# A change to a kernel

A Trainium2 kernel in Tile. Each change is traced through the code before it is run; then its result is given, and at the end why.

## The inputs

From the reference program:

~~~python
D_MODEL = 1024
BATCH = 1
SEQ = 512
DEPTH = 1
MIX_W = D_MODEL
ATT_HEADS = 8
QK_NOPE = 64
QK_ROPE = 32
V_HEAD = 64
ATT_W = ATT_HEADS * V_HEAD
Q_RANK = D_MODEL // 2
KV_RANK = D_MODEL // 4
ROPE_THETA = 10000.0
Q_BLOCK = 128
CONV_CH = MIX_W - ATT_W
CONV_GROUPS = 8
CONV_K = 31
IN_W = Q_RANK + KV_RANK + QK_ROPE + 2 * CONV_CH
PEER_HEADS = 8
PEER_NKEYS = 128
PEER_EXPERTS = PEER_NKEYS * PEER_NKEYS
PEER_TOPK = 16
PEER_DK = 128
PEER_DK_HALF = PEER_DK // 2
PEER_BLOCK = 128
PLE_DIM = 256
EPS = 1e-6
kernel_name = "hymba_mla_conformer_peer_layer"
_drawn_inputs = setup_inputs
def setup_inputs(seed: int = 0) -> dict:
    key = jax.random.key(seed)
    ks = jax.random.split(key, 32)
    f = jnp.float32
    def nrm(k, shape, scale):
        return jax.random.normal(k, shape, f) * scale
    def gain(k, shape):
        return 1.0 + 0.02 * jax.random.normal(k, shape, f)
    L = DEPTH
    x = jax.random.normal(ks[0], (BATCH, SEQ, D_MODEL), f)
    p = jax.random.normal(ks[1], (DEPTH, BATCH, SEQ, PLE_DIM), f)
    offs = jax.random.randint(ks[2], (BATCH, 1), 0, 1024, dtype=jnp.int32)
    positions = offs + jnp.arange(SEQ, dtype=jnp.int32)[None, :]
    return {
        "x": x,
        "p": p,
        "positions": positions,
        "attn_norm": gain(ks[3], (L, D_MODEL)),
        "w_in": nrm(ks[4], (L, D_MODEL, IN_W), D_MODEL ** -0.5),
        "q_norm": gain(ks[5], (L, Q_RANK)),
        "w_uq": nrm(ks[6], (L, Q_RANK, ATT_HEADS * (QK_NOPE + QK_ROPE)), Q_RANK ** -0.5),
        "kv_norm": gain(ks[7], (L, KV_RANK)),
        "w_ukv": nrm(ks[8], (L, KV_RANK, ATT_HEADS * (QK_NOPE + V_HEAD)), KV_RANK ** -0.5),
        "conv_w": nrm(ks[9], (L, CONV_K, CONV_CH), CONV_K ** -0.5),
        "conv_b": nrm(ks[10], (L, CONV_CH), 0.02),
        "conv_ln_g": gain(ks[11], (L, CONV_CH)),
        "conv_ln_b": nrm(ks[12], (L, CONV_CH), 0.02),
        "attn_out_norm": gain(ks[13], (L, ATT_W)),
        "conv_out_norm": gain(ks[14], (L, CONV_CH)),
        "w_out": nrm(ks[15], (L, MIX_W, D_MODEL), MIX_W ** -0.5),
        "ffn_norm": gain(ks[16], (L, D_MODEL)),
        "peer_wq": nrm(ks[17], (L, D_MODEL, PEER_HEADS * PEER_DK), D_MODEL ** -0.5),
        "peer_keys": nrm(ks[18], (L, PEER_HEADS, 2, PEER_NKEYS, PEER_DK_HALF), PEER_DK_HALF ** -0.5),
        "peer_u": nrm(ks[19], (L, PEER_EXPERTS, D_MODEL), D_MODEL ** -0.5),
        "peer_v": nrm(ks[20], (L, PEER_EXPERTS, D_MODEL), (PEER_HEADS ** -0.5)),
        "pl_norm": gain(ks[21], (L, D_MODEL)),
        "pl_gate_w": nrm(ks[22], (L, D_MODEL, D_MODEL), D_MODEL ** -0.5),
        "pl_gate_b": nrm(ks[23], (L, D_MODEL), 0.02),
        "pl_proj": nrm(ks[24], (L, PLE_DIM, D_MODEL), PLE_DIM ** -0.5),
        "final_norm": gain(ks[25], (D_MODEL,)),
    }
def setup_inputs(seed=0):
    import zlib
    import numpy as np
    out = dict(_drawn_inputs(seed))
    spreads = {}
    factors = {'q_norm': 3.568,
     'kv_norm': 2.769,
     'conv_ln_g': 8.748,
     'conv_ln_b': 9.706,
     'attn_out_norm': 11.121,
     'conv_out_norm': 11.647,
     'ffn_norm': 10.704,
     'pl_norm': 64.0,
     'pl_gate_b': 64.0,
     'final_norm': 7.875}
    for name, (base, spread) in spreads.items():
        noise = np.random.default_rng([zlib.crc32(name.encode()), seed]).standard_normal(out[name].shape)
        drawn = base * np.exp(spread * noise) if base else spread * noise
        out[name] = __import__('jax').numpy.asarray(drawn.astype(out[name].dtype))
    for name, factor in factors.items():
        out[name] = (out[name] * factor).astype(out[name].dtype)
    return out
~~~

## The kernel

This version passes the check below. Parts that the changes do not touch are left out, as marked.

~~~python
import math
from contextlib import ExitStack
import concourse.bass as bass
import concourse.tile as tile
from concourse import mybir
from concourse.masks import make_identity
from concourse._compat import with_exitstack
F32 = mybir.dt.float32
F32R = mybir.dt.float32r
BF16 = mybir.dt.bfloat16
F16 = mybir.dt.float16
I32 = mybir.dt.int32
U32 = mybir.dt.uint32
AF = mybir.ActivationFunctionType
ALU = mybir.AluOpType
AX = mybir.AxisListType
PSUM = bass.MemoryType.PSUM
DRAM = bass.MemoryType.DRAM
P = 128
T = 512
NT = T // P
D = 1024
KD = D // P
QR = 512
KVR = 256
RP = 32
CC = 512
INW = QR + KVR + RP + 2 * CC
NH = 8
DN = 64
DV = 64
DQ = DN + RP
CK = 31
NK = 128
TOPK = 16
NSL = NH * TOPK
PLE = 256
EPS = 1e-6
NCAND = 80
TD = 3 * P
TCH = 16
NTC = TD // TCH
GCH = 8
RING = 17
AHEAD = 2
RBUF = 3
WBUF = 4
EARLY = 66
SPILL = EARLY - 15
GSC = 32768.0
OCH = 8
OG_ACT = 2
GBUF = 4
G_EARLY = 40
G_FROM = 20
N_ROUTE = 231
CONV_PE = (1,)
TAPS = (5, 2, 5, 3)
FILL = (1.5, 1.5, 1.5, 1.5)
LAG_T = 2
LAG_V = 3
LN_AT = 20
W_PAIR = 4.3
W_SOLO = 1.9
FREQS = [1.0, 0.5623413324356079, 0.3162277638912201, 0.17782793939113617,
         0.10000000149011612, 0.05623413249850273, 0.03162277489900589,
         0.017782794311642647, 0.009999999776482582, 0.005623413249850273,
         0.003162277629598975, 0.0017782794311642647, 0.0010000000474974513,
         0.000562341301701963, 0.0003162277571391314, 0.00017782794020604342]
TWO_PI = [6.28125, 0.00193023681640625, 5.066394805908203e-06, 3.968374517882012e-09]
INV_2PI = 0.15915493667125702
HALF_PI = 1.5707963705062866
MAGIC = 12582912.0
PI_LIM = 3.1415925
PV = {"attn_norm": (0, 8), "q_norm": (8, 4), "kv_norm": (12, 2), "conv_w": (14, 124),
      "conv_b": (138, 4), "mix_norm": (142, 8), "ffn_norm": (150, 8), "pl_norm": (158, 8)}
NPV = 166
@with_exitstack
def hymba_layer(ctx, tc, x, xT, p_t, pos, pvec, conv_ln_g, conv_ln_b, w_in, w_uq, w_ukv, w_out,
                ffn_norm, peer_wq, keys_t, u_tab, u_t, v_tab, gate_w, gate_b, proj_w, final_norm, out):
    nc = tc.nc
    const = ctx.enter_context(tc.tile_pool(name="const", bufs=1))
    stat = ctx.enter_context(tc.tile_pool(name="stat", bufs=4))
    identf = const.tile([P, P], F32, name="identf")
    make_identity(nc, identf)
    identb = const.tile([P, P], BF16, name="identb")
    nc.vector.tensor_copy(identb, identf)
    maskb = const.tile([P, P], BF16, name="maskb")
    nc.gpsimd.memset(maskb, 0.0)
    nc.gpsimd.affine_select(out=maskb, in_=maskb, pattern=[[-1, P]], compare_op=ALU.is_ge,
                            fill=-1e30, base=0, channel_multiplier=1)
    mhalf = const.tile([P, 1], F32, name="mhalf")
    nc.vector.memset(mhalf, -0.5)
    pv = const.tile([P, NPV], F32, name="pv")
    nc.sync.dma_start(pv, pvec)
    pos_i = const.tile([P, NT], I32, name="pos_i")
    nc.sync.dma_start(pos_i, pos)
    def gain(name, k):
        o, n = PV[name]
        return pv[:, o + k:o + k + 1]
    def rsqrt_mean(ss, n, name):
        v = stat.tile([P, 1], F32, name=name + "_v", tag="rs_v")
        nc.vector.tensor_scalar(v, ss, 1.0 / n, EPS, op0=ALU.mult, op1=ALU.add)
        r = stat.tile([P, 1], F32, name=name + "_r", tag=name)
        nc.gpsimd.tensor_tensor(r, v, mhalf, op=ALU.pow)
        return r
    def sumsq(src, width, junk_pool, name):
        ss = stat.tile([P, 1], F32, name=name, tag="ss")
        junk = junk_pool.tile([P, D], BF16, name="junk", tag="junk", bufs=1)
        nc.scalar.activation(junk[:, :width], src, AF.Square, accum_out=ss)
        return ss
    def split_hi(hi, src, g=None):
        if g is None:
            nc.scalar.activation(hi, src, AF.Copy)
        else:
            nc.scalar.activation(hi, src, AF.Copy, scale=g)
    def split_lo(lo, src, hi, g=None):
        nc.vector.scalar_tensor_tensor(lo, src, 1.0 if g is None else g, hi.bitcast(F32),
                                       op0=ALU.mult, op1=ALU.subtract)
    def split(hi, lo, src, g=None):
        split_hi(hi, src, g)
        split_lo(lo, src, hi, g)
    def mm3(ps, lh, ll, rh, rl, first, last):
        nc.tensor.matmul(ps, lh, rh, start=first, stop=False)
        nc.tensor.matmul(ps, lh, rl, start=False, stop=False)
        nc.tensor.matmul(ps, ll, rh, start=False, stop=last)
    mixp = ctx.enter_context(tc.tile_pool(name="mixp", bufs=1))
    wst = ctx.enter_context(tc.tile_pool(name="wst", bufs=RBUF))
    def rows(w, k, c0, c1):
        return w[k * P:(k + 2) * P, c0:c1].rearrange("(i p) n -> p i n", p=P)
    def wpair(srcs, n, gains):
        r = wst.tile([P, 2, 512], F32, name="wr2", tag="wr")
        hi = wst.tile([P, 2, 512], F32R, name="wh2", tag="wh", bufs=WBUF)
        lo = wst.tile([P, 2, 512], F32R, name="wl2", tag="wl", bufs=WBUF)
        o = 0
        for src in srcs:
            w = src.shape[-1]
            nc.sync.dma_start(r[:, :, o:o + w], src)
            o += w
        if gains is None:
            split(hi[:, :, :n], lo[:, :, :n], r[:, :, :n])
        else:
            for i in range(2):
                split(hi[:, i, :n], lo[:, i, :n], r[:, i, :n], gains[i])
        return hi, lo
    dram = ctx.enter_context(tc.tile_pool(name="dram", bufs=1, space=DRAM))
    ppd = dram.tile([NT, P, D], F32, name="ppd")
    hd = dram.tile([NT, P, D], F32, name="hd")
    xd = dram.tile([P, D], F32, name="xd")
    with ExitStack() as fs:
        psp = fs.enter_context(tc.tile_pool(name="psp", bufs=7, space=PSUM))
        psc = fs.enter_context(tc.tile_pool(name="psc", bufs=1, space=PSUM))
        tmp = fs.enter_context(tc.tile_pool(name="tmp", bufs=2))
        mid = fs.enter_context(tc.tile_pool(name="mid", bufs=1))
        def bank():
            return psp.tile([P, 512], F32, name="bank", tag="bank")
        def bank4():
            return bank().rearrange("p (a b) -> p a b", a=4)
        xh = mid.tile([P, KD, T], F32R, name="xh", tag="xh")
        xl = mid.tile([P, KD, T], F32R, name="xl", tag="xl")
        rx = []
        def load_x(k):
            r = wst.tile([P, 2, 512], F32, name="xraw", tag="wr")
            nc.sync.dma_start(r, rows(xT, k, 0, T))
            for i in range(2):
                split(xh[:, k + i], xl[:, k + i], r[:, i])
        def x_stats(t):
            xr = wst.tile([P, D], F32, name="xr", tag="wr")
            nc.sync.dma_start(xr, x[t * P:(t + 1) * P, :])
            rx.append(rsqrt_mean(sumsq(xr, D, tmp, f"ssx{t}"), D, f"rx{t}"))
        waiting = []
        def flush():
            while waiting:
                waiting.pop(0)()
        def project(w, spans, gname, consume, before=None, after=None):
            n = sum(b - a for a, b in spans)
# ... lines 177 to 189 left out
            for t in range(NT):
                waiting.append(consume(t, ps[t][:, :n]))
        sin_t = mid.tile([P, NT, 16], F32, name="sin_t")
        cos_t = mid.tile([P, NT, 16], F32, name="cos_t")
        def rotary_tables():
            pos_f = mid.tile([P, NT], F32, name="pos_f")
            nc.vector.tensor_copy(pos_f, pos_i)
            ang = mid.tile([P, NT, 16], F32, name="ang")
            for i in range(16):
                nc.vector.tensor_scalar(ang[:, :, i], pos_f, FREQS[i], None, op0=ALU.mult)
            for dst, shift in ((sin_t, 0.0), (cos_t, 0.25)):
                kt = mid.tile([P, NT, 16], F32, name="kt")
# ... lines 202 to 204 left out
                red = mid.tile([P, NT, 16], F32, name="red")
# ... lines 206 to 213 left out
        yT = mid.tile([P, 4, CK - 1 + T], F32, name="yT")
        nc.vector.memset(yT[:, :, :CK - 1], 0.0)
        def use_glu(half):
            def use(t, ps):
                y = tmp.tile([P, 256], F32, name="y", tag="y", bufs=4)
                nc.scalar.activation(y, ps[:, 256:], AF.Sigmoid, scale=rx[t])
                nc.vector.scalar_tensor_tensor(y, ps[:, :256], rx[t], y, op0=ALU.mult, op1=ALU.mult)
                def turn():
                    pt = bank4()
                    for c in range(2):
                        nc.tensor.transpose(pt[:, c], y[:, c * P:(c + 1) * P], identf)
                    nc.scalar.activation(yT[:, 2 * half:2 * half + 2, CK - 1 + t * P:CK - 1 + (t + 1) * P],
                                         pt[:, :2], AF.Copy)
                return turn
            return use
        cacc = mid.tile([P, 4, T], F32, name="cacc")
        def tap(c, j):
            o = PV["conv_w"][0] + c * CK + j
            return pv[:, o:o + 1]
        def conv_dve():
            for pair in ((2, 3), (0, 1)):
                for j in range(CK):
                    for c in pair:
                        if c in CONV_PE:
                            continue
                        if j == 0:
                            nc.vector.tensor_scalar(cacc[:, c], yT[:, c, 0:T], tap(c, 0), gain("conv_b", c),
                                                    op0=ALU.mult, op1=ALU.add)
                        else:
                            nc.vector.scalar_tensor_tensor(cacc[:, c], yT[:, c, j:j + T], tap(c, j), cacc[:, c],
                                                           op0=ALU.mult, op1=ALU.add)
                        yield
        def conv_pe():
            for c in CONV_PE:
                yh = mid.tile([P, CK - 1 + T], F32R, name="yh", tag="yh")
                yl = mid.tile([P, CK - 1 + T], F32R, name="yl", tag="yl")
                split(yh, yl, yT[:, c])
                ps = psc.tile([P, T], F32, name="cps", tag="cps")
                for j in range(CK):
                    dh = tmp.tile([P, P], F32R, name="dh", tag="dh", bufs=3)
                    dl = tmp.tile([P, P], F32R, name="dl", tag="dl", bufs=3)
# ... lines 255 to 259 left out
        def taps(n):
            for _ in range(n):
                next(conv, None)
        kpe = mid.tile([P, NT, RP], F32, name="kpe")
        rq, rkv = {}, {}
        lath = mixp.tile([P, KD, T], F32R, name="lath", tag="mixh")
        latl = mixp.tile([P, KD, T], F32R, name="latl", tag="mixl")
        def use_kv(t, ps):
            kvf = tmp.tile([P, KVR], F32, name="kvf", tag="y", bufs=4)
            nc.scalar.activation(kvf, ps[:, :KVR], AF.Copy, scale=rx[t])
            nc.vector.tensor_scalar(kpe[:, t], ps[:, KVR:], rx[t], None, op0=ALU.mult)
            def turn():
                rkv[t] = rsqrt_mean(sumsq(kvf, KVR, tmp, "sskv"), KVR, f"rkv{t}")
                pt = bank4()
                for c in range(2):
                    nc.tensor.transpose(pt[:, c], kvf[:, c * P:(c + 1) * P], identf)
                split(lath[:, 4:6, t * P:(t + 1) * P], latl[:, 4:6, t * P:(t + 1) * P], pt[:, :2])
            return turn
        def use_q(t, ps):
            qf = tmp.tile([P, QR], F32, name="qf", tag="f512", bufs=4)
            nc.scalar.activation(qf, ps, AF.Copy, scale=rx[t])
            def turn():
                rq[t] = rsqrt_mean(sumsq(qf, QR, tmp, "ssq"), QR, f"rq{t}")
                pt = bank4()
                for c in range(4):
                    nc.tensor.transpose(pt[:, c], qf[:, c * P:(c + 1) * P], identf)
                split(lath[:, 0:4, t * P:(t + 1) * P], latl[:, 0:4, t * P:(t + 1) * P], pt)
            return turn
        A0 = QR + KVR + RP
        def glu_spans(half):
            c0 = A0 + half * 256
            return [(c0, c0 + 256), (c0 + CC, c0 + CC + 256)]
        project(w_in, glu_spans(1), "attn_norm", use_glu(1), before=load_x, after=lambda k: x_stats(k // 2))
        rotary_tables()
        project(w_in, glu_spans(0), "attn_norm", use_glu(0), after=lambda k: taps(TAPS[0]))
        project(w_in, [(QR, QR + KVR + RP)], "attn_norm", use_kv, after=lambda k: taps(TAPS[1]))
        project(w_in, [(0, QR)], "attn_norm", use_q, after=lambda k: taps(TAPS[2]))
        def rotate(dst, src, scale, t, heads):
            if scale is None:
                s = src
            else:
                s = tmp.tile([P, NH, RP], F32, name="rsrc", tag="rsrc")
# ... lines 302 to 305 left out
            m = tmp.tile([P, NH, 16], F32, name="rm", tag="rm")
            m = m[:, :heads]
            m2 = tmp.tile([P, NH, 16], F32, name="rm2", tag="rm2")
# ... lines 309 to 316 left out
        def tr_heads(src, h0, dst, t):
            pt = bank4()
            for j in range(4):
                nc.tensor.transpose(pt[:DQ, j], src[:, j], identf)
            nc.scalar.activation(dst[:DQ, h0:h0 + 4, t * P:(t + 1) * P], pt[:DQ], AF.Copy)
        kT = mid.tile([P, NH, T], F32, name="kT", tag="xh")
        vhl = mid.tile([P, NT, NH, 2, DV], F32R, name="vhl")
        kro = mid.tile([P, NT, RP], F32, name="kro")
        for t in range(NT):
            rotate(kro[:, t:t + 1], kpe[:, t:t + 1], None, t, 1)
        qT = mid.tile([P, NH, T], F32, name="qT", tag="xl")
        def use_ukv(c, t, ps):
            kf = tmp.tile([P, 4, DQ], F32, name="kf", tag="kf")
            nc.vector.tensor_copy(kf[:, :, DN:], kro[:, t:t + 1].to_broadcast([P, 4, RP]))
            pr = ps.rearrange("p (h d) -> p h d", h=4)
            nc.scalar.activation(kf[:, :, :DN], pr[:, :, :DN], AF.Copy, scale=rkv[t])
            vh = vhl[:, t, c * 4:c * 4 + 4, 0]
            nc.scalar.activation(vh, pr[:, :, DN:], AF.Copy, scale=rkv[t])
            nc.vector.scalar_tensor_tensor(vhl[:, t, c * 4:c * 4 + 4, 1], pr[:, :, DN:], rkv[t],
                                           vh.bitcast(F32), op0=ALU.mult, op1=ALU.subtract)
            return lambda: tr_heads(kf, c * 4, kT, t)
        def use_uq(c, t, ps):
            qs = tmp.tile([P, 4, DQ], F32, name="qs", tag="kf")
            pr = ps.rearrange("p (h d) -> p h d", h=4)
            nc.scalar.activation(qs[:, :, :DN], pr[:, :, :DN], AF.Copy, scale=rq[t])
            rotate(qs[:, :, DN:], pr[:, :, DN:], rq[t], t, 4)
            return lambda: tr_heads(qs, c * 4, qT, t)
        made = set()
        def units(c):
            for kind, w, kn, n, gname, ko, use in (("kv", w_ukv, 2, 512, "kv_norm", 4, use_ukv),
# ... lines 347 to 349 left out
                for t in range(NT):
# ... lines 351 to 357 left out
                    waiting.extend((turn, lambda key=(kind, c, t): made.add(key)))
                    if t == NT - 1 and kind == "q":
                        flush()
                    yield kn * n * 3 / 2400
        scale = DQ ** -0.5
        def tr_split(src, hi, lo, t):
            pt = bank4()
            for c in range(4):
                nc.tensor.transpose(pt[:, c], src[:, c * P:(c + 1) * P], identf)
            split(hi[:, :, t * P:(t + 1) * P], lo[:, :, t * P:(t + 1) * P], pt)
        lng = mid.tile([P, CC], F32, name="lng")
        lnb = mid.tile([P, CC], F32, name="lnb")
        nc.sync.dma_start(lng, conv_ln_g.partition_broadcast(P))
        nc.sync.dma_start(lnb, conv_ln_b.partition_broadcast(P))
        def conv_branch(t):
# ... lines 373 to 376 left out
            bs = stat.tile([P, 6], F32, name="bs", tag="bs")
            nc.vector.bn_stats(bs, cf)
            ba = stat.tile([P, 2], F32, name="ba", tag="ba")
            nc.vector.bn_aggr(ba, bs)
            rl = rsqrt_mean(ba[:, 1:2], 1, "rl")
            yield
            cn = tmp.tile([P, CC], F32, name="cn", tag="cn", bufs=3)
            nc.vector.tensor_scalar(cn, cf, ba[:, 0:1], rl, op0=ALU.subtract, op1=ALU.mult)
            nc.vector.tensor_tensor(cn, cn, lng, op=ALU.mult)
            nc.vector.tensor_tensor(cn, cn, lnb, op=ALU.add)
            th = tmp.tile([P, CC], F32, name="th", tag="junk", bufs=1)
            nc.scalar.activation(th, cn, AF.Tanh, scale=0.5)
            yield
            nc.vector.scalar_tensor_tensor(cn, th, 1.0, cn, op0=ALU.add, op1=ALU.mult)
            rc = rsqrt_mean(sumsq(cn, CC, tmp, "ssc"), 4 * CC, "rc")
            yield
            nc.vector.tensor_scalar(cn, cn, rc, 0.5, op0=ALU.mult, op1=ALU.mult)
            yield
            yield cn
        atts = {}
        def att_scores(t, h):
            nk = (t + 1) * P
            sp = bank()
            nc.tensor.matmul(sp[:, :nk], qT[:DQ, h, t * P:(t + 1) * P], kT[:DQ, h, :nk], start=True, stop=False)
            nc.tensor.matmul(sp[:, t * P:nk], identb, maskb, start=False, stop=True)
            mx = stat.tile([P, 1], F32, name="mx", tag="mx")
            nc.vector.tensor_reduce(mx, sp[:, :nk], axis=AX.X, op=ALU.max)
            nc.vector.tensor_scalar(mx, mx, -scale, None, op0=ALU.mult)
            pr = tmp.tile([P, 512], F32, name="prob", tag="f512", bufs=4)
            sm = stat.tile([P, 1], F32, name="sm", tag="sm")
            nc.scalar.activation(pr[:, :nk], sp[:, :nk], AF.Exp, bias=mx, scale=scale, accum_out=sm)
            rs = stat.tile([P, 1], F32, name="rs", tag="rs", bufs=6)
            nc.vector.reciprocal(rs, sm)
            return pr, rs
        def att_transpose(t, h, pr):
            pt = bank4()
            for j in range(t + 1):
                nc.tensor.transpose(pt[:, j], pr[:, j * P:(j + 1) * P], identf)
            ph = tmp.tile([P, 4, P], F32R, name="ph", tag="ph", bufs=3)
            pl = tmp.tile([P, 4, P], F32R, name="pl", tag="pl", bufs=3)
            split(ph[:, :t + 1], pl[:, :t + 1], pt[:, :t + 1])
            return ph, pl
        def att_values(t, h, ph, pl, rs):
            if t not in atts:
                atts[t] = tmp.tile([P, NH, DV], F32, name="att", tag="att", bufs=4)
            att = atts[t]
            av = bank()[:, :2 * DV].rearrange("p (a d) -> p a d", a=2)
            for j in range(t + 1):
                nc.tensor.matmul(av.rearrange("p a d -> p (a d)"), ph[:, j],
                                 vhl[:, j, h].rearrange("p a d -> p (a d)"), start=j == 0, stop=False)
                nc.tensor.matmul(av[:, 0], pl[:, j], vhl[:, j, h, 0], start=False, stop=j == t)
            nc.scalar.activation(att[:, h], av[:, 0], AF.Copy, scale=rs)
            nc.vector.scalar_tensor_tensor(att[:, h], av[:, 1], rs, att[:, h], op0=ALU.mult, op1=ALU.add)
            if h == NH - 1:
                af = att.rearrange("p h d -> p (h d)")
                ra = rsqrt_mean(sumsq(af, CC, tmp, "ssa"), CC, "ra")
                nc.vector.tensor_scalar(af, af, ra, None, op0=ALU.mult)
        def embedding():
            pth, ptl = wpair([rows(p_t, 0, 0, T)], T, None)
            for n in range(2):
                hi, lo = wpair([rows(proj_w, 0, n * 512, n * 512 + 512)], 512, None)
                for t in range(NT):
                    ps = bank()
                    for k in range(2):
                        mm3(ps, pth[:, k, t * P:(t + 1) * P], ptl[:, k, t * P:(t + 1) * P], hi[:, k], lo[:, k],
                            k == 0, k == 1)
                    po = tmp.tile([P, 512], F32, name="po", tag="cn", bufs=3)
                    nc.scalar.activation(po, ps, AF.Copy)
                    nc.sync.dma_start(ppd[t, :, n * 512:n * 512 + 512], po)
                    yield 1.28
        def filler():
            yield from units(0)
            yield from units(1)
            yield from conv_pe()
            made.add("conv")
            yield from embedding()
        fill = filler()
        items = [(t, h) for c in range(2) for t in range(NT) for h in range(c * 4, c * 4 + 4)]
        n_it = len(items)
        soft, tran = {}, {}
        branch = [(t, conv_branch(t)) for t in range(NT)]
        credit = 0.0
        def out_weights(k2, n):
            return wpair([rows(w_out, k2, n * 512, n * 512 + 512)], 512, [gain("mix_norm", k2), gain("mix_norm", k2 + 1)])
        def out_mm(ps, t, k, w, first, last):
            mm3(ps, mixh[:, k, t * P:(t + 1) * P], mixl[:, k, t * P:(t + 1) * P], w[0][:, k % 2], w[1][:, k % 2],
                first, last)
        first_half = []
        def out_half():
            first_half.extend(bank() for _ in range(NT))
            for k2 in (4, 6, 0, 2):
                if k2 == 0:
                    yield
                w = out_weights(k2, 0)
                for k in (k2, k2 + 1):
                    for t in range(NT):
                        out_mm(first_half[t], t, k, w, k == 4, k == 3)
                    if k2 >= 4:
                        yield
        out_first = out_half()
        def norm_step():
            if not branch:
                return False
            cn = next(branch[0][1])
            if cn is not None:
                tr_split(cn, mixh[:, 4:8], mixl[:, 4:8], branch.pop(0)[0])
            return True
        for s in range(n_it + 7):
            if s < n_it:
                t, h = items[s]
                while ("q", h // 4, t) not in made:
                    next(fill)
                soft[s] = att_scores(t, h)
            if 0 <= s - LAG_T < n_it:
                tran[s - LAG_T] = att_transpose(*items[s - LAG_T], soft[s - LAG_T][0])
            credit += FILL[items[s][0]] if s < n_it else 0.0
            while credit > 0:
                w = next(fill, None)
                if w is None:
                    break
                credit -= w
            taps(TAPS[3])
            if 0 <= s - LAG_V < n_it:
                i = s - LAG_V
                att_values(*items[i], *tran.pop(i), soft.pop(i)[1])
            if s == LN_AT:
                while "conv" not in made:
                    next(fill)
                for _ in conv:
                    pass
                mixh = mixp.tile([P, KD, T], F32R, name="mixh", tag="mixh")
                mixl = mixp.tile([P, KD, T], F32R, name="mixl", tag="mixl")
            if s >= LN_AT:
                norm_step()
            if s >= n_it and not branch:
                next(out_first, None)
            if s == n_it + LAG_V:
                h1 = mid.tile([P, NT, D], F32, name="h1", tag="vhl")
                nc.sync.dma_start(h1, x.rearrange("(t p) d -> p t d", p=P))
            if 0 <= s - LAG_V - 3 < n_it and items[s - LAG_V - 3][1] == NH - 1:
                t = items[s - LAG_V - 3][0]
                tr_split(atts.pop(t).rearrange("p h d -> p (h d)"), mixh[:, 0:4], mixl[:, 0:4], t)
        while norm_step():
            pass
        for _ in out_first:
            pass
        for t in range(NT):
            nc.vector.tensor_tensor(h1[:, t, :512], first_half[t], h1[:, t, :512], op=ALU.add)
        fng = mid.tile([P, D], F32, name="fng", tag="yT")
        nc.sync.dma_start(fng, ffn_norm.partition_broadcast(P))
        ps = [bank() for _ in range(NT)]
        for k2 in (0, 2):
            w = out_weights(k2, 1)
            for k in (k2, k2 + 1):
                for t in range(NT):
                    out_mm(ps[t], t, k, w, k == 0, False)
        ws = {k2: out_weights(k2, 1) for k2 in (4, 6)}
        xnh, xnl = mixh, mixl
        xt = mid.tile([P, NT, D], F32, name="xt", tag="xh")
        def normed(t):
            nc.vector.tensor_tensor(h1[:, t, 512:], ps[t], h1[:, t, 512:], op=ALU.add)
            nc.sync.dma_start(hd[t], h1[:, t])
            rf = rsqrt_mean(sumsq(h1[:, t], D, tmp, "ssf"), D, "rf")
            nc.vector.scalar_tensor_tensor(xt[:, t], h1[:, t], rf, fng, op0=ALU.mult, op1=ALU.mult)
            if t == 0:
                nc.sync.dma_start(xd, xt[:, t])
        def turned(t):
            for g in range(2):
                pt = bank4()
                for c in range(4):
                    nc.tensor.transpose(pt[:, c], xt[:, t, (g * 4 + c) * P:(g * 4 + c + 1) * P], identf)
                split(xnh[:, g * 4:g * 4 + 4, t * P:(t + 1) * P], xnl[:, g * 4:g * 4 + 4, t * P:(t + 1) * P], pt)
        for t in range(NT):
            for k in range(4, KD):
                out_mm(ps[t], t, k, ws[k // 2 * 2], False, k == KD - 1)
            normed(t)
            if t >= 2:
                turned(t - 2)
        for _ in fill:
            pass
        for t in (2, 3):
            turned(t)
    hpool = ctx.enter_context(tc.tile_pool(name="hpool", bufs=1))
    acc0 = hpool.tile([P, D], F32, name="acc0")
    xn0 = hpool.tile([P, D], F32, name="xn0")
    gd = dram.tile([NTC, P, NK, TCH], F32, name="gd")
    ad = dram.tile([SPILL, P, TD], F32, name="ad")
    pidx = hpool.tile([P, NSL], I32, name="pidx")
    pg0 = hpool.tile([P, NSL], F32, name="pg0")
    nc.sync.dma_start(acc0, hd[0])
    nc.sync.dma_start(xn0, xd)
    dense = ExitStack()
    ps_a = dense.enter_context(tc.tile_pool(name="ps_a", bufs=2, space=PSUM))
    s8 = ExitStack()
    s8p = s8.enter_context(tc.tile_pool(name="s8p", bufs=4, side="right"))
    sc = [s8p.tile([P, 2 * NH, NK], F32, name=f"sc{t}", tag="s8") for t in range(NT)]
    with ExitStack() as fs:
        ps_mm = fs.enter_context(tc.tile_pool(name="ps_mm", bufs=4, space=PSUM))
        mid = fs.enter_context(tc.tile_pool(name="mid", bufs=1))
        for g in range(2):
            kraw = mid.tile([P, 4, 2 * NK], F32, name="kraw", tag="kraw")
            nc.vector.memset(kraw, 0.0)
            nc.sync.dma_start(kraw[0:64, :, 0:NK], keys_t[0][:, g * 4:g * 4 + 4])
            nc.sync.dma_start(kraw[64:128, :, NK:], keys_t[1][:, g * 4:g * 4 + 4])
            kbh = mid.tile([P, 4, 2 * NK], F32R, name="kbh", tag="kbh")
            kbl = mid.tile([P, 4, 2 * NK], F32R, name="kbl", tag="kbl")
            split(kbh, kbl, kraw)
            qTh = mid.tile([P, 4, T], F32R, name="pqh", tag="pqh")
            qTl = mid.tile([P, 4, T], F32R, name="pql", tag="pql")
            ps = [ps_mm.tile([P, 512], F32, name="qps", tag="mm") for _ in range(4)]
            for k2 in range(0, KD, 2):
                hi, lo = wpair([rows(peer_wq, k2, g * 512, g * 512 + 512)], 512, None)
                for i in range(2):
                    k = k2 + i
                    for j in range(4):
                        mm3(ps[j], hi[:, i, j * P:(j + 1) * P], lo[:, i, j * P:(j + 1) * P], xnh[:, k], xnl[:, k],
                            k == 0, k == KD - 1)
            for j in range(4):
                split(qTh[:, j], qTl[:, j], ps[j])
            for t in (1, 2, 3, 0):
                for j in range(0, 4, 2):
                    h = g * 4 + j
                    ps = ps_mm.tile([P, 512], F32, name="sps", tag="mm")
                    for i in range(2):
                        mm3(ps[:, i * 256:(i + 1) * 256], qTh[:, j + i, t * P:(t + 1) * P],
                            qTl[:, j + i, t * P:(t + 1) * P], kbh[:, j + i], kbl[:, j + i], True, True)
                    nc.scalar.activation(sc[t][:, 2 * h:2 * h + 4].rearrange("p a n -> p (a n)"), ps, AF.Copy)
    acts = {}
    actp = dense.enter_context(tc.tile_pool(name="actp", bufs=RING))
    ready = {}
    def stage(key, src, shape):
        r = wst.tile(shape, F32, name="tr", tag="wr")
        nc.sync.dma_start(r, src)
        hi = wst.tile(shape, F32R, name="th", tag="wh", bufs=WBUF)
        lo = wst.tile(shape, F32R, name="tl", tag="wl", bufs=WBUF)
        split(hi, lo, r)
        ready[key] = (hi, lo)
    def prep_act(e):
        if ("A", e) not in ready:
            stage(("A", e), u_t[e], [P, KD, P])
    def dense_act(e):
        hi, lo = ready.pop(("A", e))
        ps = ps_a.tile([P, TD], F32, name="aps", tag="a")
        for k in range(KD):
            mm3(ps, hi[:, k], lo[:, k], xnh[:, k, P:], xnl[:, k, P:], k == 0, k == KD - 1)
        a = actp.tile([P, TD], F32, name="act", tag="act")
        nc.scalar.activation(a, ps, AF.Gelu)
        if e < SPILL:
            nc.sync.dma_start(ad[e], a)
        else:
            acts[e] = a
    gat = dense.enter_context(tc.tile_pool(name="gat", bufs=GBUF))
    gact = gat.tile([P, NSL], F32, name="gact", bufs=1)
    def gathered():
        for s in range(NSL):
            g = gat.tile([P, D], F32, name="gu", tag="g")
            nc.gpsimd.indirect_dma_start(out=g, out_offset=None, in_=u_tab,
                                         in_offset=bass.IndirectOffsetOnAxis(ap=pidx[:, s:s + 1], axis=0))
            junk = gat.tile([P, D], BF16, name="gj", tag="gj", bufs=1)
# ... lines 636 to 641 left out
        for s in range(NSL):
            g = gat.tile([P, D], F32, name="gv", tag="g")
# ... lines 644 to 648 left out
    with ExitStack() as fs:
        ps_g = fs.enter_context(tc.tile_pool(name="ps_g", bufs=4, space=PSUM))
        ps_tr = fs.enter_context(tc.tile_pool(name="ps_tr", bufs=2, space=PSUM))
        tmp = fs.enter_context(tc.tile_pool(name="tmp", bufs=1))
        ohp = fs.enter_context(tc.tile_pool(name="ohp", bufs=2))
        mid = fs.enter_context(tc.tile_pool(name="mid", bufs=1))
        iok = mid.tile([P, NK, OCH], F16, name="iok")
        nc.gpsimd.iota(iok, pattern=[[1, NK], [0, OCH]], base=0, channel_multiplier=0,
                       allow_small_or_imprecise_dtypes=True)
        def topk(t):
            s = sc[t]
            tv = tmp.tile([P, NH, 2, TOPK], F32, name="tv", tag="tv")
            ti = tmp.tile([P, NH, 2, TOPK], U32, name="ti", tag="ti")
# ... lines 662 to 670 left out
            cand = tmp.tile([P, NH, NCAND], F32, name="cand", tag="cand")
# ... lines 672 to 678 left out
            bv = tmp.tile([P, NH, TOPK], F32, name="bv", tag="bv")
            bp = tmp.tile([P, NH, TOPK], U32, name="bp", tag="bp")
# ... lines 681 to 688 left out
            ge = tmp.tile([P, NH, TOPK], F32, name="ge", tag="ge")
            nc.vector.tensor_tensor(ge, bv, bv[:, :, 0:1].to_broadcast([P, NH, TOPK]), op=ALU.subtract)
            nc.scalar.activation(ge, ge, AF.Exp)
            gs = stat.tile([P, NH], F32, name="gs", tag="gs")
            nc.vector.tensor_reduce(gs, ge, axis=AX.X, op=ALU.add)
            nc.vector.reciprocal(gs, gs)
            pg = pg0 if t == 0 else tmp.tile([P, NSL], F32, name="pg", tag="pg")
# ... lines 696 to 699 left out
            s3 = tmp.tile([P, NSL], I32, name="s3", tag="s3")
            l3 = tmp.tile([P, NSL], I32, name="l3", tag="l3")
            nc.vector.tensor_scalar(s3, bpf, 3, None, op0=ALU.logical_shift_right)
            nc.vector.tensor_scalar(l3, bpf, 7, None, op0=ALU.bitwise_and)
            s3f = tmp.tile([P, NSL], F32, name="s3f", tag="s3f")
            aa = tmp.tile([P, NSL], BF16, name="aa", tag="aa")
            bb = tmp.tile([P, NSL], BF16, name="bb", tag="bb")
            t1 = tmp.tile([P, NSL], F32, name="t1", tag="t1")
# ... lines 708 to 710 left out
            t2 = tmp.tile([P, NSL], F32, name="t2", tag="t2")
            nc.vector.tensor_scalar(t2, s3, 1.0, 8.0, op0=ALU.is_equal, op1=ALU.mult)
            nc.vector.tensor_tensor(bb, t1, t2, op=ALU.add)
            tib = tmp.tile([P, NH, 2, TOPK], BF16, name="tib", tag="tib")
            nc.vector.tensor_copy(tib, ti)
            sel = tmp.tile([P, 2, NSL], F32, name="sel", tag="sel")
            for c, ab in ((0, aa), (1, bb)):
                for j0, w in ((0, 8), (8, 16)):
                    oh = tmp.tile([P, TOPK, NH, 8], BF16, name="oh", tag="oh")
# ... lines 720 to 724 left out
                    yield
                    while w > 2:
                        w //= 2
                        nc.vector.tensor_tensor(oh[:, 0:w], oh[:, 0:w], oh[:, w:2 * w], op=ALU.add)
# ... lines 729 to 731 left out
            if t == 0:
                nc.vector.scalar_tensor_tensor(pidx, sel[:, 0], float(NK), sel[:, 1], op0=ALU.mult, op1=ALU.add)
                return
            pt = ps_tr.tile([P, 4, P], F32, name="str", tag="tr")
            nc.tensor.transpose(pt[:, 0], sel[:, 0], identf)
            nc.tensor.transpose(pt[:, 1], sel[:, 1], identf)
            nc.tensor.transpose(pt[:, 2], pg, identf)
            ids = ohp.tile([P, 2, P], F16, name="ids", tag="ids")
            nc.vector.tensor_copy(ids, pt[:, 0:2])
            gh = ohp.tile([P, P], F16, name="gh", tag="gh")
            gl = ohp.tile([P, P], F16, name="gl", tag="gl")
            gs = ohp.tile([P, P], F32, name="gsc", tag="gsc")
# ... lines 744 to 747 left out
            for c in range(P // TCH):
                stg = s8p.tile([P, NK, TCH], F32, name="stg", tag="s8")
                for c0 in range(0, TCH, OCH):
                    cs = slice(c * TCH + c0, c * TCH + c0 + OCH)
                    o1 = ohp.tile([P, NK, OCH], F16, name="o1", tag="o1")
                    o2 = ohp.tile([P, NK, OCH], F16, name="o2", tag="o2")
                    og = ohp.tile([P, 2, NK, OCH], F16, name="og", tag="og")
                    def bc(a, o=0):
                        return a[:, cs][:, o:].unsqueeze(1).to_broadcast([P, NK, OCH - o])
                    nc.vector.tensor_tensor(o1, iok, bc(ids[:, 0]), op=ALU.is_equal)
                    nc.vector.tensor_tensor(o2, iok, bc(ids[:, 1]), op=ALU.is_equal)
# ... lines 759 to 765 left out
                    for q in range(0, OCH, 4):
                        gp = ps_g.tile([P, 4, NK], F32, name="gp", tag="gp")
                        for i in range(4):
                            nc.tensor.matmul(gp[:, i], o1[:, :, q + i], og[:, 0, :, q + i], start=True, stop=False)
                            nc.tensor.matmul(gp[:, i], o1[:, :, q + i], og[:, 1, :, q + i], start=False, stop=True)
                        nc.scalar.activation(stg[:, :, c0 + q:c0 + q + 4].rearrange("p n t -> p t n"), gp, AF.Copy,
                                             scale=1.0 / GSC)
                nc.sync.dma_start(gd[(t - 1) * (P // TCH) + c], stg)
        def route():
            for t in (0, 1, 2, 3):
                yield from topk(t)
# ... lines 777 to 780 left out
        for e in range(EARLY):
            prep_act(e + AHEAD)
            dense_act(e)
            n_rt = (e + 1) * N_ROUTE / EARLY
            while done < n_rt:
                next(rt, None)
                done += 1
            n_g = (e + 1 - G_FROM) * G_EARLY / (EARLY - G_FROM)
            while ngat < n_g:
                next(gu, None)
                ngat += 1
        for _ in rt:
            pass
    s8.close()
    with ExitStack() as fs:
        wv = fs.enter_context(tc.tile_pool(name="wv", bufs=2))
        cfp = fs.enter_context(tc.tile_pool(name="cfp", bufs=2))
        vst = ExitStack()
        ps_v = vst.enter_context(tc.tile_pool(name="ps_v", bufs=1, space=PSUM))
        vps = [[ps_v.tile([P, 512], F32, name=f"vps{b}{n}") for n in range(2)] for b in range(3)]
        gch = {}
        def load_gates(c):
            gch[c] = cfp.tile([P, NTC, GCH, TCH], F32, name="gch", tag="gch")
            nc.sync.dma_start(gch[c].rearrange("p c n t -> p c (n t)"),
                              gd[:, :, c * GCH:(c + 1) * GCH, :].rearrange("c p n t -> p c (n t)"))
        def prep_out(e):
            stage(("V", e), v_tab.rearrange("(a b) d -> b a d", b=NK)[e], [P, D])
            if e < SPILL:
                a = cfp.tile([P, TD], F32, name="aback", tag="aback")
                nc.sync.dma_start(a, ad[e])
            else:
                a = acts.pop(e)
            c = e // GCH
            cf = cfp.tile([P, TD], F32, name="cf", tag="cf")
            nc.vector.tensor_tensor(cf.rearrange("p (c t) -> p c t", t=TCH), a.rearrange("p (c t) -> p c t", t=TCH),
                                    gch[c][:, :, e % GCH], op=ALU.mult)
            ch = cfp.tile([P, TD], F32R, name="ch", tag="ch", bufs=WBUF)
            cl = cfp.tile([P, TD], F32R, name="cl", tag="cl", bufs=WBUF)
            split(ch, cl, cf)
            ready["C", e] = (ch, cl)
        def dense_out(e, first, last):
            hi, lo = ready.pop(("V", e))
            ch, cl = ready.pop(("C", e))
            for b in range(3):
                bs = slice(b * P, (b + 1) * P)
                for n in range(2):
                    cs = slice(n * 512, (n + 1) * 512)
                    mm3(vps[b][n], ch[:, bs], cl[:, bs], hi[:, cs], lo[:, cs], first, last)
# ... lines 829 to 832 left out
        def background(w):
            nonlocal ngat, spent
            spent += w
            want = G_EARLY + spent / total * (2 * NSL - G_EARLY)
            while ngat < 2 * NSL and ngat < want:
                next(gu, None)
                ngat += 1
        units = []
        for i in range(NK):
            if i < npair:
                units.append(("A", EARLY + i))
            units.append(("V", i))
        load_gates(order[0] // GCH)
        def prep(u):
            kind, i = u
            if kind == "A":
                prep_act(i)
                return
            if i % GCH == 1 and i + GCH < NK:
                load_gates(order[i + GCH] // GCH)
            prep_out(order[i])
        for u in units[:AHEAD]:
            prep(u)
        for j, (kind, i) in enumerate(units):
            if j + AHEAD < len(units):
                prep(units[j + AHEAD])
            if kind == "A":
                dense_act(i)
                background(W_PAIR / 2)
            else:
                dense_out(order[i], i == 0, i == NK - 1)
                background(W_PAIR / 2 if i < npair else W_SOLO)
        for _ in gu:
            pass
        hs_h = mixp.tile([P, KD, T], F32R, name="hs_h", tag="mixh")
        hs_l = mixp.tile([P, KD, T], F32R, name="hs_l", tag="mixl")
        hrow = [acc0]
        for b in range(3):
            ht = gat.tile([P, D], F32, name="ht", tag="g")
            nc.sync.dma_start(ht, hd[b + 1])
            hrow.append(ht)
        def head(t, pool, tag):
            r = rsqrt_mean(sumsq(hrow[t], D, gat, "ssp"), D, "rp")
            hs = gat.tile([P, D], F32, name="hs", tag="hs", bufs=1)
            nc.vector.tensor_scalar(hs, hrow[t], r, None, op0=ALU.mult)
            for g in range(2):
                pt = pool.tile([P, 512], F32, name="hst", tag=tag).rearrange("p (a b) -> p a b", a=4)
                for c in range(4):
                    nc.tensor.transpose(pt[:, c], hs[:, (g * 4 + c) * P:(g * 4 + c + 1) * P], identf)
                split(hs_h[:, g * 4:g * 4 + 4, t * P:(t + 1) * P], hs_l[:, g * 4:g * 4 + 4, t * P:(t + 1) * P], pt)
        def gate_weights(n):
            return [wpair([rows(gate_w, k, n * 512, n * 512 + 512)], 512,
                          [gain("pl_norm", k), gain("pl_norm", k + 1)]) for k in range(0, KD, 2)]
        def gate_mm(ps, t, k, w):
            hi, lo = w[k // 2]
            mm3(ps, hs_h[:, k, t * P:(t + 1) * P], hs_l[:, k, t * P:(t + 1) * P], hi[:, k % 2], lo[:, k % 2],
                k == 0, k == KD - 1)
        head(0, ps_a, "a")
        g0 = []
        for n in range(2):
            ps = ps_a.tile([P, 512], F32, name="g0", tag="a")
            w = gate_weights(n)
            for k in range(KD):
                gate_mm(ps, 0, k, w)
            g0.append(ps)
        for b in range(3):
            for n in range(2):
# ... lines 900 to 902 left out
        with ExitStack() as ts:
            ps_t = ts.enter_context(tc.tile_pool(name="ps_t", bufs=6, space=PSUM))
            tail = ts.enter_context(tc.tile_pool(name="tail", bufs=1))
            gb = tail.tile([P, D], F32, name="gb")
            nc.sync.dma_start(gb, gate_b.partition_broadcast(P))
            fg = tail.tile([P, D], F32, name="fg")
# ... lines 909 to 911 left out
            def finish(t, n, ps):
                cs = slice(n * 512, (n + 1) * 512)
                pq = wv.tile([P, 512], F32, name="pq", tag="pq")
                nc.sync.dma_start(pq, ppd[t, :, cs])
                gt = wv.tile([P, 512], F32, name="gt", tag="gt")
# ... lines 917 to 927 left out
            ps = [ps_t.tile([P, 512], F32, name="gps", tag="t") for _ in range(3)]
# ... lines 929 to 935 left out
            for t in range(1, NT):
                pl = ps_t.tile([P, 512], F32, name="gpl", tag="t")
# ... lines 938 to 941 left out
def kernel(x, p, positions, attn_norm, w_in, q_norm, w_uq, kv_norm, w_ukv, conv_w, conv_b, conv_ln_g,
# ... lines 943 to 947 left out
    def A(v):
        return np.ascontiguousarray(np.asarray(v))
    def cols(v, n):
        return np.asarray(v).reshape(n, P).T
    x2 = A(x)[0]
    cw = np.asarray(conv_w)[0]
# ... lines 954 to 966 left out
    }
    nc = bacc.Bacc("TRN2", target_bir_lowering=False, num_devices=1)
    arrays, args = {}, []
    for name, v in ins.items():
        a = A(v)
        arrays["in_" + name] = a
        args.append(nc.dram_tensor("in_" + name, a.shape, mybir.dt.from_np(a.dtype), kind="ExternalInput").ap())
    args.append(nc.dram_tensor("out_y", (T, D), F32, kind="ExternalOutput").ap())
    with tile.TileContext(nc) as tc:
        hymba_layer(tc, *args)
    r = run_bass_kernel_spmd(nc, [arrays], core_ids=[0])
    return r.results[0]["out_y"].reshape(1, T, D)
~~~

## The check

Each version is built for the chip and then run in the instruction-level simulator with its race detector on. The run must end, and the outputs must be finite and agree with the reference within bounds. A version can fail by a data race, a semaphore race, a deadlock, NaN or inf, wrong values, a read of memory that it has not written, or a refusal by the build. The simulator fills memory that was never written with NaN and refuses most reads of bytes that still belong to an earlier tile. Tile gives a tile its slot at its first write; tiles of one tag take their slots in the order in which the code first writes them, while other ready work may be reordered; a deadlock over slots is found when the kernel is built. The race detector takes semaphore waits and drains, with what follows from them, as order. Queue order serves between TensorE's matmuls and transposes, except in the row-tile case below; on another engine it does not order a compute instruction's write after an earlier compute instruction's read, whatever the distance. It also counts as data races, when nothing orders them, two engines on one PSUM bank and 32-partition quadrant, reads included; two matmuls from different row tiles of one tiling mode into one bank and quadrant; and two Pool instructions in which different Q7 cores both read or both write the same 16 partitions, the cores being counted from each operand's start partition. A wait on an engine's compute instruction covers its earlier compute instructions. Most reads of SBUF or PSUM bytes last written under another tensor's name are refused, padding included.

## Change 1, to the kernel above

~~~diff
--- before.py
+++ after.py
@@ -55,11 +55,12 @@
 G_FROM = 20
 N_ROUTE = 231
 CONV_PE = (1,)
-TAPS = (5, 2, 5, 3)
-FILL = (1.5, 1.5, 1.5, 1.5)
+TAPS = (6, 2, 6, 2)
+FILL = (2, 2, 1.5, 1.5, 1, 1, 1, 1)
 LAG_T = 2
 LAG_V = 3
 LN_AT = 20
+LN_EVERY = 2
 W_PAIR = 4.3
 W_SOLO = 1.9
 FREQS = [1.0, 0.5623413324356079, 0.3162277638912201, 0.17782793939113617,
@@ -474,13 +475,16 @@
                     if k2 >= 4:
                         yield
         out_first = out_half()
-        def norm_step():
-            if not branch:
-                return False
-            cn = next(branch[0][1])
-            if cn is not None:
-                tr_split(cn, mixh[:, 4:8], mixl[:, 4:8], branch.pop(0)[0])
-            return True
+        active = []
+        def norm_step(start):
+            if branch and start:
+                active.append(branch.pop(0))
+            for it in list(active):
+                cn = next(it[1])
+                if cn is not None:
+                    tr_split(cn, mixh[:, 4:8], mixl[:, 4:8], it[0])
+                    active.remove(it)
+            return bool(active)
         for s in range(n_it + 7):
             if s < n_it:
                 t, h = items[s]
@@ -489,7 +493,7 @@
                 soft[s] = att_scores(t, h)
             if 0 <= s - LAG_T < n_it:
                 tran[s - LAG_T] = att_transpose(*items[s - LAG_T], soft[s - LAG_T][0])
-            credit += FILL[items[s][0]] if s < n_it else 0.0
+            credit += FILL[s // 4] if s < n_it else 0.0
             while credit > 0:
                 w = next(fill, None)
                 if w is None:
@@ -507,8 +511,8 @@
                 mixh = mixp.tile([P, KD, T], F32R, name="mixh", tag="mixh")
                 mixl = mixp.tile([P, KD, T], F32R, name="mixl", tag="mixl")
             if s >= LN_AT:
-                norm_step()
-            if s >= n_it and not branch:
+                norm_step((s - LN_AT) % LN_EVERY == 0)
+            if n_it <= s < n_it + 4 and not branch and not active:
                 next(out_first, None)
             if s == n_it + LAG_V:
                 h1 = mid.tile([P, NT, D], F32, name="h1", tag="vhl")
@@ -516,7 +520,7 @@
             if 0 <= s - LAG_V - 3 < n_it and items[s - LAG_V - 3][1] == NH - 1:
                 t = items[s - LAG_V - 3][0]
                 tr_split(atts.pop(t).rearrange("p h d -> p (h d)"), mixh[:, 0:4], mixl[:, 0:4], t)
-        while norm_step():
+        while norm_step(True):
             pass
         for _ in out_first:
             pass
~~~

### Trace

1. The diff, hunk by hunk.
   - `TAPS` becomes (6, 2, 6, 2): how many conv taps on `cacc`/`yT` are issued at each place.
   - `FILL` grows to eight entries, and `FILL[items[s][0]]` becomes `FILL[s // 4]`: the pacing of `fill` (units, conv_pe, embedding).
   - `LN_EVERY = 2` and `active`: up to several `conv_branch` generators advance together. Tags touched are `cn`, `junk`, `bank`, `bs`, `ba`, `rl`, `rc`, `rs_v`, `ss`, and `mixh/mixl[:, 4:8]`.
   - `out_first` is pulled only at s = 32..35, once no branch is left. This touches four `bank` slots, `wr/wh/wl`, and reads of `mixh`.
   - The drain loop calls `norm_step(True)`.

2. Taps. With k stepping by 2 (`x_stats(k // 2)` is indexed that way), each project makes four `after` calls: 24 + 8 + 24 = 56 taps instead of 48. The pair (2, 3) holds 62 taps, so c = 0 is first read in the main loop, after the half-0 projection and two later projections. Does the larger first call read yT too soon? Its sixth tap is c = 3, j = 2; the first two, c = 2 and c = 3 at j = 0, already span `yT[:, c, 0:T]`, and their place in the code is the same for 5 or 6. Most of `project` is left out, but the count only changes j. In the loop, 21 calls of 2 by s = 20 would give 42 more, 98 against 93 in total; `next(conv, None)` absorbs the surplus and `for _ in conv` drains any rest.

3. `FILL[s // 4]`: s = 0 gives 0, s = 17 gives 4, s = 31 gives 7; for s ≥ 32 the conditional does not evaluate the index. Could attention run ahead of its heads? `while ("q", h // 4, t) not in made: next(fill)` still stands ahead of `att_scores`, and `while "conv" not in made` stands at s = 20. Slower filling therefore only forces more there.

4. Where the embedding ends up. A kv unit weighs 1.28 and a q unit 4·384·3/2400 = 1.92. After s = 20 the credit added is 11 for s = 21..31, and eight embedding units cost 10.24. The eighth starts while credit exceeds zero, which needs more than 8.96, so it fits unless s = 20 leaves a debt beyond 2. The weight that conv_pe yields is left out. If some units remain, `for _ in fill` issues them later. The leftovers would hold `pth` and one `hi` in `wh` (4 slots), leaving two for `ws` at (4, 6), which is exactly enough.

5. Stages of `conv_branch`. The first four lines are left out; the printed ones give five stops: statistics, tanh, square sum, scaling, `yield cn`. Taking no hidden stop, starts fall at s = 20, 22, 24, 26 (`(s - LN_AT) % LN_EVERY == 0`) and ends at 24, 26, 28, 30. Iterating over `list(active)` while removing from `active` is sound. After the loop both lists are empty, so `norm_step(True)` returns False. The return value drops unstarted branches only when `active` empties while `branch` does not; here all four have started by s = 26.

6. Is `junk` (bufs=1) overrun? `th` of a branch is written at S + 1 and read at S + 2; the next branch writes its `th` at S + 3, after this branch's `ssc` at S + 2. Two `th` tiles never overlap. Inside one step, the older branch runs first.

7. But `att_values` also calls `sumsq` with the `junk` tag at h = 7, items 19, 23, 27, 31, hence s = 22, 26, 30, 34, ahead of `norm_step`. At s = 22 the order of first writes is th0, junk(ssa), junk(ssc0), while th0's read `scalar_tensor_tensor(cn, th, 1.0, cn, ...)` comes after junk(ssa) in the code. Does this form a cycle? junk(ssa) waits for that read; the read needs only `th` and `cn`, both written in the previous step, and needs nothing from `ssa` or `ra`. It is ready work and can be placed ahead of the waiting square. At s = 26 th2 (written at 25) meets the same pattern with the same answer. No cycle.

8. `cn` (bufs=3), shared with `po`. Live: cn0 21–24, cn1 23–26, cn2 25–28, cn3 27–30, so at most two at a time, with `po` tiles between that free after their own DMA to `ppd`. Worst case: a `po` waits on cn0 while holding its `bank`. cn0 is freed by the transposes at s = 24, which need one bank; seven exist, and the banks held at that time are cf of one branch, one or two embedding outputs and those of the attention, which ACT/DVE reads free. cn0's later stages ask for no new `cn` tile. Progress is assured.

9. Statistics tiles: `ba` and `rl` live over one yield, `rc` over one; the pool has 4 buffers and at most two branches have any of them live. `ss` and `rs_v` are consumed in the same call. These close on `bufs=4`.

10. `out_half` inside the loop. The question is whether it reads `mixh[:, 0:4]` before `tr_split` of the attention writes it. That happens at s = 25, 29, 33, 37 for t = 0..3. The yield `if k2 >= 4` is inside the loop over k, so pulls at s = 32, 33, 34, 35 do k = 4, 5, 6, 7 and stop. The bound `s < n_it + 4` gives at most four pulls; k = 0..3 is issued only by `for _ in out_first` after the loop, past s = 37. The reads of `mixh[:, 4:8]` follow the last branch's `tr_split` at s = 30, guarded by `not branch and not active`.

11. Banks after s = 32: first_half holds four of seven. What remains is att_transpose at 32 and 33, att_values at 32..34, `tr_split` at 33 and 37: each takes one bank and frees it through ACT/DVE reads that need no later bank. Three suffice. The accumulation groups of first_half sit in whole separate banks, which matters because, per the Trainium skill on PSUM, a starting matmul clears the bits of its entire bank in the quadrants it writes; `k == 4` starts each bank once.

12. `h1` takes the `vhl` slot at s = 35; the last `vhl` read is item 31 at s = 34. `mixh` takes lath's slot after all units have been forced by "conv". The new pulls move neither.

13. Weighing: no fault is established. The riskiest new access is the early `out_mm` on `mixh`, closed by `if n_it <= s < n_it + 4 and not branch and not active`. Next is the single `junk` slot under interleaved branches, closed by the read of `th` depending on nothing queued behind it. The remaining doubt is in the unseen head of `conv_branch`. The forecast is a pass.

Verdict before the run: it passes the check (chance of passing: 87 in 100).

### Result

The version passed the check.

## Why change 1 passed

A near version read memory that it had not written, or went out of bounds:

~~~text
RuntimeError: Attempt to read data for sbuf tensor mixh_2156 (id: 392) accessed memory that's potentially conflicting with
  - lath_110 (line 266, id: 19)
~~~

From that version to this one:

~~~diff
--- before.py
+++ after.py
@@ -56,10 +56,10 @@
 N_ROUTE = 231
 CONV_PE = (1,)
-TAPS = (5, 2, 5, 3)
-FILL = (1.5, 1.5, 1.5, 1.5, 1.5, 1.5, 1.5, 1.5)
+TAPS = (6, 2, 6, 2)
+FILL = (2, 2, 1.5, 1.5, 1, 1, 1, 1)
 LAG_T = 2
 LAG_V = 3
-LN_AT = 16
-LN_EVERY = 3
+LN_AT = 20
+LN_EVERY = 2
 W_PAIR = 4.3
 W_SOLO = 1.9
@@ -513,5 +513,5 @@
             if s >= LN_AT:
                 norm_step((s - LN_AT) % LN_EVERY == 0)
-            if s >= n_it and not branch and not active:
+            if n_it <= s < n_it + 4 and not branch and not active:
                 next(out_first, None)
             if s == n_it + LAG_V:
~~~

The riskiest place is the early output projection. In `out_half`, `if k2 == 0: yield` makes a fifth stop after the four for k = 4..7, so a sixth pull issues k = 0..3 for every t. Attention's part of `mixh[:, 0:4]` for t = 3 is written by `tr_split` when `s - LAG_V - 3` is 31, at s = 37, and that line stands below the pull in the loop body.

In the near version `if s >= n_it and not branch and not active` pulls from s = 32: the fifth pull falls at s = 36 and the sixth at s = 37, ahead of that `tr_split`. The t = 3 matmuls then read `mixh` bytes that nobody has written under that name, in the slot that `lath` (tag `mixh`) held. The message says this: `mixh_2156` against `lath_110`; that the matmul is the reader is likely, as no instruction is named. Its branches, by the printed yields, end at s = 29, so the other hunk does not matter here.

Now `n_it <= s < n_it + 4` allows pulls only at s = 32..35, k = 4..7, whose halves the branches filled by s = 30. k = 0..3 wait for `for _ in out_first`, after the loop. The deciding rule is the check's: most reads of bytes last written under another tensor's name are refused, as the near version's read of `mixh` was.

On a chip. No chip run of this version is shown, and a pass in the simulator leaves that open.

The trace in hindsight. The forecast was right. Step 10 decided it: it ran the pulls at s = 32..35, stopped them at k = 7, set the last attention `tr_split` at s = 37, and named the bound that the near version lacks. The recounts hold: 98 taps against 93, eight embedding units at 10.24 against 11 credit, starts at s = 20, 22, 24, 26, square sums at s = 22, 26, 30, 34. Steps 2, 4, 5 and 8 rest partly on left-out lines (project, conv_pe's yields, the head of conv_branch). The pass settles for the simulator the doubts over the single `junk` slot, the `cn` slots and the hidden head of conv_branch. The trace did not work out what a fifth and sixth pull would do.

To carry over. When a generator is pulled inside a software-pipelined loop, count its yields, the bare ones included, and check that no pull reaches a read of a tile part whose write comes later in the loop, in the same trip included.
